# A change to a kernel

A Trainium2 kernel in Tile. Each change is traced through the code before it is run; then its result is given, and at the end why.

## The inputs

From the reference program:

~~~python
D_MODEL = 1024
BATCH = 1
SEQ = 1024
DEPTH = 1
MEM_LEN = 256
NORM_EPS = 1e-6
MASK_VALUE = -1e30
TINY = 1e-30
HG_HEADS = 4
HG_DK = 128
HG_DV = 128
HG_WIDTH = HG_HEADS * HG_DK
HG_VWIDTH = HG_HEADS * HG_DV
HG_CHUNK = 64
DA_HEADS = 4
DA_DK = 64
DA_DV = 2 * DA_DK
DA_WIDTH = DA_HEADS * 2 * DA_DK
DA_VWIDTH = DA_HEADS * DA_DV
Q_BLOCK = 128
ALIBI_MAX_BIAS = 8.0
RW_HEADS = 8
RW_HEAD = 64
RW_WIDTH = RW_HEADS * RW_HEAD
RW_DECAY_RANK = 64
RW_A_RANK = 64
RW_GATE_RANK = 128
RW_COLS = 3 * RW_WIDTH + RW_DECAY_RANK + RW_A_RANK + RW_GATE_RANK
RW_GN_EPS = 64e-5
RW_SPLITS = (RW_WIDTH, 2 * RW_WIDTH, 3 * RW_WIDTH, 3 * RW_WIDTH + RW_DECAY_RANK,
             3 * RW_WIDTH + RW_DECAY_RANK + RW_A_RANK)
N_BRANCH = 3
BRANCH_WIDTH = 512
OFF_HG_F = HG_WIDTH
OFF_HG_I = 2 * HG_WIDTH
OFF_HG_G = OFF_HG_I + HG_VWIDTH
OFF_DA_Q = OFF_HG_G + HG_VWIDTH
OFF_DA_K = OFF_DA_Q + DA_WIDTH
OFF_DA_V = OFF_DA_K + DA_WIDTH
OFF_RW = OFF_DA_V + DA_VWIDTH
XA_HEADS = 4
D_FF = 2816
~~~

The reference program's inputs, by name, type and shape:

~~~text
x: float32 [1, 1024, 1024]
mem: float32 [1, 256, 1024]
norm_mix_g: float32 [1, 1024]
w_in: float32 [1, 1024, 8448]
b_gate: float32 [1, 3072]
hgrn_lb_param: float32 [1, 512]
hgrn_norm_g: float32 [1, 512]
diff_lambda: float32 [1, 4, 64]
diff_subln_g: float32 [1, 128]
rwkv_mu: float32 [1, 1792]
rwkv_w0: float32 [1, 512]
rwkv_w_up: float32 [1, 64, 512]
rwkv_a0: float32 [1, 512]
rwkv_a_up: float32 [1, 64, 512]
rwkv_g_up: float32 [1, 128, 512]
rwkv_k_k: float32 [1, 512]
rwkv_k_a: float32 [1, 512]
rwkv_r_k: float32 [1, 8, 64]
rwkv_ln_g: float32 [1, 512]
rwkv_ln_b: float32 [1, 512]
w_branch: float32 [1, 3, 512, 1024]
w_out: float32 [1, 1024, 1024]
norm_xa_g: float32 [1, 1024]
norm_mem_g: float32 [1, 1024]
xa_wq: float32 [1, 1024, 1024]
xa_wkv: float32 [1, 1024, 2048]
xa_wo: float32 [1, 1024, 1024]
norm_ffn_g: float32 [1, 1024]
ffn_w_up: float32 [1, 1024, 5632]
ffn_conv_w: float32 [1, 3, 2816]
ffn_conv_b: float32 [1, 2816]
ffn_w_down: float32 [1, 2816, 1024]
final_norm_g: float32 [1024]
~~~

## The kernel

This version passes the check below. Parts that the changes do not touch are left out, as marked.

~~~python
import itertools
import math
from contextlib import ExitStack
import numpy as np
import concourse.bacc as _bacc
import concourse.bass as bass
import concourse.tile as tile
from concourse import mybir
from concourse.bass_utils import run_bass_kernel_spmd
F32 = mybir.dt.float32
F32R = mybir.dt.float32r
U8 = mybir.dt.uint8
# ... lines 13 to 17 left out
P = 128
S = 1024
DM = 1024
NK = 8
OFF_HG, OFF_DA, OFF_RW, OFF_GATE, N_IN = 0, 2048, 3584, 5376, 8448
D_FF = 2816
NFF = 22
N = dict(turn=5, up=5, g=7, ss=12, b=8, pa=8, m1=8, g1=12, pk=5, pr=4, R=5, TA=5, M=5, Y=5, c=2, out=7, code=72, cg=36,
# ... lines 26 to 77 left out
class K:
    def __init__(self, tc, I, ctx):
        self.tc, self.nc, self.I, self.ctx = tc, tc.nc, I, ctx
    def setup(self):
        nc, tc, I, ctx = self.nc, self.tc, self.I, self.ctx
        cp = self.cp = ctx.enter_context(tc.tile_pool(name="consts", bufs=1, side="right"))
# ... lines 84 to 101 left out
    def open_w(self, ctx):
        self.wp = ctx.enter_context(self.tc.tile_pool(name="w", bufs=2))
    def wsplit(self, src, pool=None):
        nc, wp = self.nc, pool or self.wp
        shape = list(src.shape)
        raw = (self.rawp or self.wp).tile(shape, F32, tag="raw", name="raw")
        nc.sync.dma_start(out=raw, in_=src)
        hi = wp.tile(shape, F32R, tag="whi", name="whi")
        lo = wp.tile(shape, F32R, tag="wlo", name="wlo")
        nc.scalar.copy(out=hi, in_=raw)
        self.nsplit = getattr(self, "nsplit", 0) + 1
        eng = nc.vector if self.nsplit % self.lo_dve == 0 else nc.gpsimd
        eng.tensor_tensor(out=lo, in0=raw, in1=hi.bitcast(F32), op=ALU.subtract)
        return hi, lo
    def job(self, src, evac, xhi, xlo, nk=NK, late=False):
        nc = self.nc
        hi, lo = self.wsplit(src)
        ps = self.dps.tile([P, 1024], F32, tag="d", name="ps_d")
        order = [(k, h) for h in range(2) for k in range(nk)] if late else [(k, h) for k in range(nk) for h in range(2)]
        for n, (k, h) in enumerate(order):
            o = ps[:, 512 * h:512 * h + 512]
            nc.tensor.matmul(o, lhsT=hi[:, k, :], rhs=xhi(k, h), start=(k == 0), stop=False)
            yield
            nc.tensor.matmul(o, lhsT=hi[:, k, :], rhs=xlo(k, h), start=False, stop=False)
            yield
            nc.tensor.matmul(o, lhsT=lo[:, k, :], rhs=xhi(k, h), start=False, stop=(k == nk - 1))
            if n == 2 * nk - 1:
                evac(ps)
# ... lines 130 to 135 left out
    stream = iter(())
    fed = 0
    def feed(self, n, after):
        with self.tc.issue_after(after.ins):
            for _ in range(n):
                next(self.stream, None)
        self.fed += n
    def upto(self, n):
        while self.fed < n:
            next(self.stream, None)
            self.fed += 1
    def fill(self, n):
        for _ in range(n):
            next(self.stream, None)
# ... lines 150 to 153 left out
    def make_hT(self, pool, xp):
        nc = self.nc
        self.hT = [[pool.tile([P, NK, 512], F32R, name=f"hT{p}{h}") for h in range(2)] for p in ("hi", "lo")]
# ... lines 157 to 172 left out
    def rwkv(self, o_dram, gate_jobs):
        nc, tc, I = self.nc, self.tc, self.I
        V, A, G, T = nc.vector, nc.scalar, nc.gpsimd, nc.tensor
        with ExitStack() as ctx:
            sp = ctx.enter_context(tc.tile_pool(name="rws", bufs=1))
            bp = ctx.enter_context(tc.tile_pool(name="rwb", bufs=1))
            dp = ctx.enter_context(tc.tile_pool(name="rwd", bufs=2, space=bass.MemoryType.DRAM))
            cps = ctx.enter_context(tc.tile_pool(name="rwc", bufs=2, space=PSUM))
            mask = sp.tile([P, P], F32, name="rwmask")
            nc.sync.dma_start(out=mask, in_=I["c_rwmask"])
            ones = sp.tile([P, 1], F32, name="ones")
            G.memset(ones, 1.0)
            ind = sp.tile([P, 2], F32, name="ind")
            nc.sync.dma_start(out=ind, in_=I["c_ind"])
            blk = sp.tile([P, P], F32, name="blk")
            nc.sync.dma_start(out=blk, in_=I["c_blk"])
            idd = sp.tile([P, 64], F32, name="idd")
            V.tensor_copy(out=idd[0:64, :], in_=self.ident[0:64, 0:64])
            V.tensor_copy(out=idd[64:128, :], in_=self.ident[64:128, 64:128])
            TT = sp.tile([P, 16, 64], F32, name="TT")
            G.memset(TT, 0.0)
            d = sp.tile([P, 38], F32, name="rwpar")
# ... lines 195 to 204 left out
            def tl(tag, shape=None, bufs=1, dt=F32):
                return bp.tile(shape or [P, S], dt, tag=tag, name=tag, bufs=bufs)
            def zjob(c0, mi, out):
                def evac(ps):
                    t1 = tl("t1", [P, S + 1])
                    V.memset(t1[:, 0:1], 0.0)
                    A.activation(out=t1[:, 1:], in_=ps, func=AF.Identity, scale=self.pc("rwkv_mu", mi))
                    V.scalar_tensor_tensor(out=out(), in0=ps, scalar=omu[:, mi:mi + 1], in1=t1[:, 0:S], op0=ALU.mult, op1=ALU.add)
                yield from self.job(self.w_in(OFF_RW + c0), evac, self.hhi, self.hlo)
# ... lines 214 to 216 left out
            nbank = itertools.count()
            def bank(nm):
                if next(nbank) % 2:
# ... lines 220 to 225 left out
            def turn(src, dst, g0=0, g1=2, n=None, scale=None):
                for g in range(g0, g1):
# ... lines 228 to 232 left out
                    for e in range(2):
                        for c2 in range(2):
# ... lines 235 to 240 left out
                            else:
                                A.copy(out=o, in_=ps4[hv[c2], :, e, :])
            wa_dram = dp.tile([2, 4, P, S], F32, name="wa_dram", bufs=1)
            g_dram = dp.tile([4, P, S], F32, name="g_dram", bufs=1)
# ... lines 245 to 250 left out
            def codes():
                wus = tl("AR", [P, 2, 2, 512], bufs=2, dt=F32R)
                wuh, wul = wus[:, 0], wus[:, 1]
                A.copy(out=wuh, in_=wu)
                V.tensor_tensor(out=wul, in0=wu, in1=wuh.bitcast(F32), op=ALU.subtract)
                wdad = tl("Y")
                zshift(1536, 12, wdad)
                A.activation(out=wdad[0:64, :], in_=wdad[0:64, :], func=AF.Tanh)
                xs = tl("E", [P, 2, S], dt=F32R)
                for j, (a, b) in enumerate(((hv[0], hv[1]), (hv[1], hv[0]))):
                    A.copy(out=xs[a, j, :], in_=wdad[a, :])
                    V.tensor_tensor(out=xs[b, j, :], in0=wdad[a, :], in1=xs[a, j, :].bitcast(F32), op=ALU.subtract)
# ... lines 263 to 274 left out
            def code_gates():
# ... lines 276 to 281 left out
                for p in range(4):
                    g_ = tl(("Y", "Vt")[p % 2])
                    for hs in halves:
# ... lines 285 to 287 left out
                        A.copy(out=g_[:, hs], in_=ps)
                    nc.sync.dma_start(out=g_dram[p], in_=g_)
            Z = [{} for _ in range(4)]
# ... lines 291 to 300 left out
            def pre_k(p):
                pp = slice(p, p + 1)
                W = Z[p]
                k_ = W["k"]
# ... lines 305 to 311 left out
                gam = W["gam"] = tl("gam", [P, 16, 65])
# ... lines 313 to 316 left out
                gC = W["gC"] = tl("gC", [P, 16], bufs=2)
# ... lines 318 to 320 left out
                AR = W["AR"] = tl("AR", [P, 2, 16, 64], bufs=2)
                V.scalar_tensor_tensor(out=AR[:, 0], in0=ch(k_), scalar=nkk[:, pp], in1=gam[:, :, 0:64], op0=ALU.mult, op1=ALU.mult)
                B, Kt = W["B"], W["K"] = tl("B", [P, 16, 64], bufs=2), tl("Kt", [P, 16, 64], bufs=2)
# ... lines 324 to 330 left out
                rc, rinv = W["rc"], W["rinv"] = tl("rc", [P, 8, 2], bufs=2), tl("rinv", [P, 16], bufs=2)
# ... lines 332 to 334 left out
                for e in range(2):
                    for c2 in range(2):
                        A.copy(out=rinv[hv[e], c2::2], in_=rc[hv[c2], :, e])
                A.activation(out=tha, in_=tha, func=AF.Identity, scale=hka[:, pp], bias=cka[:, pp])
                V.tensor_tensor(out=k_, in0=k_, in1=tha, op=ALU.mult)
                ma = mid_a(p, W)
                next(ma)
# ... lines 342 to 344 left out
            def pre_rv(p):
                W = Z[p]
                k_, r_, v_, gam, AR = (W[n] for n in ("k", "r", "v", "gam", "AR"))
                V.tensor_tensor(out=AR[:, 1], in0=ch(r_), in1=gam[:, :, 1:65], op=ALU.mult)
                V.scalar_tensor_tensor(out=r_, in0=r_, scalar=self.pc("rwkv_r_k", p), in1=k_, op0=ALU.mult, op1=ALU.mult)
                bonus = W["bonus"] = dp.tile([P, S], F32, tag="bonus", name="bonus")
# ... lines 351 to 357 left out
            def mid_a(p, W):
                AR, B, rinv = W["AR"], W["B"], W["rinv"]
# ... lines 360 to 373 left out
                D, Q, X = tl("thw", [64, 32, 32]), tl("tha", [64, 32, 32]), tl("tmpa", [64, 1024])
                nc.sync.dma_start(out=D, in_=scr.rearrange("e b c i t -> (e b c) i t"))
                nc.sync.dma_start(out=Q.rearrange("p i t -> p (i t)"), in_=I["c_eye32"].to_broadcast([64, 1024]))
                for i in range(31):
                    n, m = i + 1, 31 - i
                    x3 = X[:, 0:n * m].rearrange("p (a b) -> p a b", b=m)
# ... lines 380 to 399 left out
                self.feed(N["m1"], i)
                for a in (0, 64):
                    A.copy(out=M1[a + 32:a + 64], in_=ps3[a + 32:a + 64])
# ... lines 403 to 409 left out
                for a in (0, 64):
                    A.copy(out=TT[a:a + 32, :, 32:64], in_=ps3[a:a + 32])
            def mid_b(p, W):
                AR, B, Kt, v_, rc, rinv = (W[n] for n in ("AR", "B", "K", "v", "rc", "rinv"))
                Vt, Ktt = W["V"], W["Kt"] = tl("Vt", [P, 16, 64]), tl("Ktt", [P, 16, 64])
                E = W["E"] = tl("E", [P, 16, 320])
# ... lines 416 to 438 left out
            def mid_c(p, W):
                AR, E, Vt = (W[n] for n in ("AR", "E", "V"))
                ARc = AR.rearrange("p j c t -> p c j t")
                for g in range(2):
# ... lines 443 to 446 left out
                    A.copy(out=E[:, 8 * g:8 * g + 8, 192:256], in_=ps.rearrange("p (c t) -> p c t", t=64))
                for g in range(4):
# ... lines 449 to 452 left out
                    A.copy(out=E[:, 4 * g:4 * g + 4, 128:256], in_=ps.rearrange("p (j t) -> p j t", t=128))
# ... lines 454 to 460 left out
            def chain(p, W):
                AR, E, Vt, Ktt, gC = (W[n] for n in ("AR", "E", "V", "Kt", "gC"))
                S_ = W["Y"] = tl("Y", [P, 16, 64])
                def outputs(g):
# ... lines 465 to 471 left out
                    self.feed(N["Y"], i)
                    A.copy(out=S_[:, 8 * g:8 * g + 8, :], in_=ps.rearrange("p (c t) -> p c t", t=64))
# ... lines 474 to 484 left out
            def out(p, W):
                for g in range(2):
                    self.fill(N["out"])
                    Y = W["Y"][:, 8 * g:8 * g + 8, :]
                    hs = halves[g]
                    st, st2 = tl("gst", [P, 8]), tl("gst2", [P, 8])
                    V.tensor_reduce(out=st, in_=Y, op=ALU.add, axis=AX.X)
                    G.tensor_scalar(out=st, in0=st, scalar1=-1.0 / 64, scalar2=None, op0=ALU.mult)
                    V.tensor_tensor(out=Y, in0=Y, in1=st.unsqueeze(2).to_broadcast([P, 8, 64]), op=ALU.add)
                    yq = tl("o2", [P, 8, 64])
                    A.activation(out=yq, in_=Y, func=AF.Square)
                    V.tensor_reduce(out=st2, in_=yq, op=ALU.add, axis=AX.X)
                    G.tensor_scalar(out=st2, in0=st2, scalar1=1.0 / 64, scalar2=64e-5, op0=ALU.mult, op1=ALU.add)
                    G.tensor_tensor(out=st2, in0=st2, in1=self.mhalf[:, 0:8], op=ALU.pow)
                    V.tensor_tensor(out=Y, in0=Y, in1=st2.unsqueeze(2).to_broadcast([P, 8, 64]), op=ALU.mult)
                    bv = tl("o1", [P, 512])
                    nc.sync.dma_start(out=bv, in_=W["bonus"][:, hs])
                    o = tl("o2", [P, 512])
                    turn(Y, ch(o), g, g + 1)
# ... lines 504 to 514 left out
            next(co)
            run(zj(0, "k"))
            self.stream = itertools.chain(zj(0, "r"), zj(0, "v"))
# ... lines 518 to 521 left out
            next(pk)
# ... lines 523 to 525 left out
            self.stream = itertools.chain(zj(1, "k"), self.stream)
            self.fill(48)
            run(pk)
            for p in range(4):
                W = Z[p]
                mb = mid_b(p, W)
                next(mb)
                if p < 3:
# ... lines 534 to 536 left out
                    next(pk)
                    self.drain()
                    self.stream = itertools.chain(zj(p + 1, "r"), zj(p + 1, "v"), gates(GB))
                    self.fed = 0
                else:
                    self.stream = itertools.chain(self.stream, gates(GC))
                run(mb)
                mid_c(p, W)
                chain(p, W)
                if p < 3:
                    self.upto(96)
                    pre_rv(p + 1)
                    if p < 2:
                        self.stream = itertools.chain(zj(p + 2, "k"), self.stream)
                out(p, W)
# ... lines 552 to 555 left out
    def gate_jobs(self, pool, th_dram, js):
# ... lines 557 to 560 left out
        for j in js:
            def evac(ps, j=j):
                th = pool.tile([P, S], F32, tag="th", name="th", bufs=1)
                nc.scalar.activation(out=th, in_=ps, func=AF.Tanh, scale=0.5, bias=self.hb[:, j:j + 1])
                nc.sync.dma_start(out=th_dram[j], in_=th)
            yield from self.job(self.w_in(OFF_GATE + P * j), evac, self.hhi, self.hlo)
# ... lines 567 to 569 left out
    def diff_setup(self, sp, tp):
        nc, I = self.nc, self.I
        V, A, G, T = nc.vector, nc.scalar, nc.gpsimd, nc.tensor
# ... lines 573 to 576 left out
        G.tensor_tensor(out=l2, in0=lam[:, 0::2, :], in1=lam[:, 1::2, :], op=ALU.mult)
        ls = tp.tile([P, 2], F32, name="ls")
        V.tensor_reduce(out=ls, in_=l2, op=ALU.add, axis=AX.X)
        A.activation(out=ls, in_=ls, func=AF.Exp)
        self.nlam = sp.tile([P, 1], F32, name="nlam")
        V.tensor_tensor(out=self.nlam, in0=ls[:, 1:2], in1=ls[:, 0:1], op=ALU.subtract)
        V.tensor_scalar(out=self.nlam, in0=self.nlam, scalar1=-0.2, scalar2=None, op0=ALU.add)
        self.subg = sp.tile([P, 1], F32, name="subg")
        G.tensor_scalar(out=self.subg, in0=self.pc("diff_subln_g"), scalar1=0.8, scalar2=None, op0=ALU.mult)
    def diff_dense(self, bp, h):
        nc = self.nc
        V, A = nc.vector, nc.scalar
        hv = (slice(0, 64), slice(64, 128))
        def tl(tag, shape=None, dt=F32R):
            return bp.tile(shape or [P, S], dt, tag=tag, name=tag, bufs=1)
        def queries(ps):
            Q2 = self.da["Q2"] = tl("a_q", [P, 2, S])
            for c in range(2):
                A.activation(out=Q2[hv[c], c, :], in_=ps[hv[c]], func=AF.Copy, scale=0.125)
                V.scalar_tensor_tensor(out=Q2[hv[1 - c], c, :], in0=ps[hv[c]], scalar=0.125, in1=Q2[hv[c], c, :].bitcast(F32),
                                       op0=ALU.mult, op1=ALU.subtract)
        def keys(ps):
            K2, Kl = self.da["K2"], self.da["Kl"] = tl("a_k", [P, 2, S]), tl("a_kl", [P, 2, S])
            for c in range(2):
                for e in range(2):
                    A.copy(out=K2[hv[e], c, :], in_=ps[hv[c]])
                for e in range(2):
                    V.tensor_tensor(out=Kl[hv[e], c, :], in0=ps[hv[c]], in1=K2[hv[c], c, :].bitcast(F32), op=ALU.subtract)
        def values(ps):
            vT = self.da["vT"] = tl("a_vT", dt=F32)
            A.copy(out=vT, in_=ps)
# ... lines 608 to 610 left out
    def diff_head(self, bp, pps, h, o_dram):
        nc, I = self.nc, self.I
        V, A, G, T = nc.vector, nc.scalar, nc.gpsimd, nc.tensor
        hv = (slice(0, 64), slice(64, 128))
        Q2, K2, Kl, vT = (self.da[n] for n in ("Q2", "K2", "Kl", "vT"))
        def tl(tag, shape=None, bufs=1, dt=F32):
            return bp.tile(shape or [P, S], dt, tag=tag, name=tag, bufs=bufs)
# ... lines 618 to 620 left out
        for g in range(2):
# ... lines 622 to 624 left out
            A.copy(out=Vt[:, 4 * g:4 * g + 4, :], in_=ps.rearrange("p (j v) -> p j v", v=P))
        O = tl("a_O", [P, 8, P])
        for j in range(8):
# ... lines 628 to 643 left out
            if n > 512:
                V.tensor_reduce(out=nm, in_=mx, op=ALU.max, axis=AX.X)
# ... lines 646 to 656 left out
            for g in range(0, j + 1, 4):
# ... lines 658 to 662 left out
                A.copy(out=aT[:, g:g + m, :], in_=ps[:, 0:P * m].rearrange("p (i q) -> p i q", q=P))
# ... lines 664 to 669 left out
        A.activation(out=sq, in_=O.rearrange("p j v -> p (j v)"), func=AF.Square)
        ss = tl("a_ss", [P, 8])
        V.tensor_reduce(out=ss, in_=sq.rearrange("p (j v) -> p j v", v=P), op=ALU.add, axis=AX.X)
        G.tensor_scalar(out=ss, in0=ss, scalar1=1.0 / P, scalar2=1e-6, op0=ALU.mult, op1=ALU.add)
        G.tensor_tensor(out=ss, in0=ss, in1=self.mhalf[:, 0:8], op=ALU.pow)
        G.tensor_tensor(out=O, in0=O, in1=ss.unsqueeze(2).to_broadcast([P, 8, P]), op=ALU.mult)
# ... lines 676 to 682 left out
    def hgrn_setup(self, sp, tp):
        nc, I = self.nc, self.I
        V, A, G, T = nc.vector, nc.scalar, nc.gpsimd, nc.tensor
        p_ = self.pcs("hgrn_lb_param")
        e = tp.tile([P, 4], F32, name="lb_e")
        G.tensor_tensor(out=e, in0=p_, in1=p_, op=ALU.subtract)
        A.activation(out=e, in_=e, func=AF.Exp)
        r = tp.tile([P, 4], F32, name="lb_r")
        V.reciprocal(out=r, in_=e)
        V.tensor_tensor(out=e, in0=e, in1=r, op=ALU.mult)
        self.lb = sp.tile([P, 4], F32, name="lb")
        V.tensor_tensor(out=self.lb, in0=e, in1=e, op=ALU.subtract)
        self.olb = sp.tile([P, 4], F32, name="olb")
        V.tensor_scalar(out=self.olb, in0=self.lb, scalar1=-1.0, scalar2=1.0, op0=ALU.mult, op1=ALU.add)
        self.hgn = sp.tile([P, 4], F32, name="hgn")
        G.tensor_scalar(out=self.hgn, in0=self.pcs("hgrn_norm_g"), scalar1=0.5, scalar2=None, op0=ALU.mult)
        self.reset128 = sp.tile([P, S], BF16, name="reset128")
        G.memset(self.reset128, 1.0)
        G.memset(self.reset128[:, 0::128], 0.0)
        self.lvl = sp.tile([P, 8, P], U8, name="lvl")
        lvf = tp.tile([P, 8, P], F32, name="lvf")
        nc.sync.dma_start(out=lvf, in_=I["c_lvl"])
        V.tensor_copy(out=self.lvl, in_=lvf)
    def hgrn_dense(self, bp, h):
        nc = self.nc
        V, A = nc.vector, nc.scalar
        hh = slice(h, h + 1)
        def tl(tag):
            return bp.tile([P, S], F32, tag=tag, name=tag, bufs=1)
        def forget(ps):
# ... lines 713 to 720 left out
            V.tensor_tensor(out=b, in0=e, in1=L, op=ALU.subtract)
            V.tensor_scalar(out=b, in0=b, scalar1=math.log(1e-30), scalar2=None, op0=ALU.max)
            V.tensor_tensor_scan(out=b, data0=self.reset128, data1=b, initial=0.0, op0=ALU.mult, op1=ALU.add)
            V.tensor_tensor(out=k_, in0=x, in1=L, op=ALU.subtract)
# ... lines 725 to 730 left out
        def values(ps):
            vT = self.hg["vT"] = tl("h_x")
            A.copy(out=vT, in_=ps)
# ... lines 734 to 736 left out
    def hgrn_gate(self, bp, h):
        nc = self.nc
        def gate(ps):
            sg = self.hg["sg"] = bp.tile([P, S], F32, tag="h_ke", name="h_ke", bufs=1)
# ... lines 741 to 743 left out
    def hgrn_head(self, bp, pps, h, o_dram, stream):
        nc, I = self.nc, self.I
        V, A, G, T = nc.vector, nc.scalar, nc.gpsimd, nc.tensor
        hh = slice(h, h + 1)
        b, k_, q_, vT = (self.hg[n] for n in ("b", "k", "q", "vT"))
        def tl(tag, shape=None, bufs=1, dt=F32):
            return bp.tile(shape or [P, S], dt, tag=tag, name=tag, bufs=bufs)
        Vt = tl("h_V", [P, 8, P])
        for g in range(2):
# ... lines 753 to 755 left out
            A.copy(out=Vt[:, 4 * g:4 * g + 4, :], in_=ps.rearrange("p (j v) -> p j v", v=P))
        b3 = b.rearrange("p (c t) -> p c t", t=P)
        qe, ke, el = tl("h_qe"), tl("h_ke"), tl("h_el", [P, 8])
        A.activation(out=qe, in_=b, func=AF.Exp)
        V.tensor_copy(out=el, in_=qe[:, 127::128])
        G.tensor_tensor(out=qe, in0=qe, in1=q_, op=ALU.mult)
        G.tensor_tensor(out=ke.rearrange("p (c t) -> p c t", t=P), in0=b3[:, :, 127:128].to_broadcast([P, 8, P]), in1=b3, op=ALU.subtract)
        A.activation(out=ke, in_=ke, func=AF.Exp)
        V.tensor_tensor(out=ke, in0=ke, in1=k_, op=ALU.mult)
        kt = tl("h_L", [P, 8, P])
        for g in range(2):
# ... lines 767 to 769 left out
            A.copy(out=kt[:, 4 * g:4 * g + 4, :], in_=ps.rearrange("p (j v) -> p j v", v=P))
# ... lines 771 to 785 left out
        for li, hl in enumerate((64, 32, 16, 8, 4, 2, 1, 0)):
            if hl:
# ... lines 788 to 792 left out
                G.tensor_tensor(out=M4[:, :, 0, :], in0=mid, in1=b4[:, :, 0, :], op=ALU.subtract)
                G.tensor_tensor(out=M4[:, :, 1, :], in0=b4[:, :, 1, :], in1=mid, op=ALU.subtract)
# ... lines 795 to 839 left out
        A.activation(out=sq, in_=O.rearrange("p j v -> p (j v)"), func=AF.Square)
        ss = tl("h_ss", [P, 8])
        V.tensor_reduce(out=ss, in_=sq.rearrange("p (j v) -> p j v", v=P), op=ALU.add, axis=AX.X)
        G.tensor_scalar(out=ss, in0=ss, scalar1=1.0 / P, scalar2=1e-6, op0=ALU.mult, op1=ALU.add)
        G.tensor_tensor(out=ss, in0=ss, in1=self.mhalf[:, 0:8], op=ALU.pow)
        V.tensor_tensor(out=O, in0=O, in1=ss.unsqueeze(2).to_broadcast([P, 8, P]), op=ALU.mult)
# ... lines 846 to 855 left out
    def attn_mixers(self, o_da, o_hg, fill, tail):
        tc = self.tc
        with ExitStack() as ctx:
            sp = ctx.enter_context(tc.tile_pool(name="mxs", bufs=1))
            with tc.tile_pool(name="mxt", bufs=1) as tp:
                self.diff_setup(sp, tp)
                self.hgrn_setup(sp, tp)
# ... lines 863 to 868 left out
            for h in range(4):
                a, b = n + ND_AT[h], n + ND_AT[h] + NG_AT[h]
                self.stream = itertools.chain(self.hgrn_dense(hp, h), fill(range(n, a)))
                self.diff_head(ap, pps, h, o_da)
                self.drain()
                more = (self.diff_dense(ap, h + 1), fill(range(a, b))) if h < 3 else (fill(range(a, b)), tail)
                self.hgrn_head(hp, pps, h, o_hg, itertools.chain(self.hgrn_gate(hp, h), *more))
# ... lines 876 to 878 left out
    def memory(self, qk_dram, vo_dram, xp, side):
        nc, tc, I = self.nc, self.tc, self.I
        V, A, G, T = nc.vector, nc.scalar, nc.gpsimd, nc.tensor
        with ExitStack() as ctx:
            sp = ctx.enter_context(tc.tile_pool(name="mem", bufs=1))
            bp = ctx.enter_context(tc.tile_pool(name="memb", bufs=2))
            self.rawp = ctx.enter_context(tc.tile_pool(name="memr", bufs=4))
            wp = ctx.enter_context(tc.tile_pool(name="memw", bufs=3))
            kp = ctx.enter_context(tc.tile_pool(name="memp", bufs=2, space=PSUM))
            mT = [sp.tile([P, NK, 256], F32R, name=f"mT{n}") for n in ("hi", "lo")]
# ... lines 889 to 896 left out
            for h in range(4):
                kv = [bp.tile([P, 4, 256], F32R, tag=f"kv{n}", name=f"kv{n}") for n in ("hi", "lo")]
                for m in range(4):
                    hi, lo = self.wsplit(I["t_kv"][8 * (m // 2) + 2 * h + m % 2], wp)
                    ps = kp.tile([P, 512], F32, tag="kv", name="ps_kv")
                    o = ps[:, 0:256]
                    for k in range(NK):
                        T.matmul(o, lhsT=hi[:, k, :], rhs=mT[0][:, k, :], start=(k == 0), stop=False)
                        T.matmul(o, lhsT=hi[:, k, :], rhs=mT[1][:, k, :], start=False, stop=False)
                        T.matmul(o, lhsT=lo[:, k, :], rhs=mT[0][:, k, :], start=False, stop=(k == NK - 1))
                    A.copy(out=kv[0][:, m, :], in_=o)
                    V.tensor_tensor(out=kv[1][:, m, :], in0=o, in1=kv[0][:, m, :].bitcast(F32), op=ALU.subtract)
                    next(side, None)
                wt = [self.wsplit(I["t_wq"][256 * h + P * d:256 * h + P * d + P, :], wp) for d in range(2)]
# ... lines 911 to 926 left out
                for t in range(2):
# ... lines 928 to 937 left out
                    A.copy(out=vo, in_=ps)
                    nc.sync.dma_start(out=vo_dram[h, :, :, t, :].rearrange("c p n -> p c n"),
                                      in_=vo.rearrange("p (c n) -> p c n", n=512))
            for _ in side:
                pass
            self.rawp, self.lo_dve = None, 2
    def tokmajor(self, src, xt, evac):
        nc = self.nc
        for h, c in [(h, c) for h in range(2) for c in range(2)]:
# ... lines 947 to 952 left out
            for kq in range(4):
                hi, lo = self.wsplit(src[kq, c], self.w2 if kq % 2 else None)
                for i in range(4):
                    for k in (2 * kq, 2 * kq + 1):
                        xh, xl = (blk(xt[a][h], k // 4)[:, k % 4, P * i:P * i + P] for a in range(2))
                        for n, (x, w) in enumerate(((xh, hi), (xh, lo), (xl, hi))):
                            nc.tensor.matmul(ps[i], lhsT=x, rhs=w[:, k % 2, :], start=(k == 0 and n == 0), stop=(k == NK - 1 and n == 2))
                    if kq == 3:
                        evac(c, 4 * h + i, ps[i])
    def gain(self, pool, src, bufs=1):
# ... lines 963 to 988 left out
    def to_T(self, xn, T2, i, gs=(0, 1)):
        nc = self.nc
        ts = slice(P * (i % 4), P * (i % 4) + P)
        for g in gs:
# ... lines 993 to 996 left out
            hi, lo = (blk(T2[a][i // 4], g)[:, :, ts] for a in range(2))
            nc.scalar.copy(out=hi, in_=p3)
            nc.vector.tensor_tensor(out=lo, in0=p3, in1=hi.bitcast(F32), op=ALU.subtract)
    def halves(self, nm):
        return [[[self.quad(f"{nm}{p}{h}") for g in range(2)] for h in range(2)] for p in ("hi", "lo")]
    def quad(self, nm, dt=F32R, shape=(P, 4, 512)):
        return self.actp.tile(list(shape), dt, tag="act", name=nm)
    def branch(self, o, pool=None):
        nc = self.nc
        parts = ohi, olo = [], []
        for g in range(2):
            raw = None if pool else self.quad("oraw", F32, (P, 2, S))
            for t, nm in ((ohi, "ohi"), (olo, "olo")):
                t.append(pool.tile([P, 2, S], F32R, tag=f"{nm}{g}", name=nm) if pool else self.quad(nm, shape=(P, 2, S)))
            for k in range(2):
                x = self.wp.tile([P, S], F32, tag="raw", name="oraw") if pool else raw[:, k, :]
                nc.sync.dma_start(out=x, in_=o[2 * g + k])
                nc.scalar.copy(out=ohi[g][:, k, :], in_=x)
                nc.vector.tensor_tensor(out=olo[g][:, k, :], in0=x, in1=ohi[g][:, k, :].bitcast(F32), op=ALU.subtract)
        return parts
    def merge(self, n, th_dram, pool, parts, mT=None):
        nc, I = self.nc, self.I
        V, A, G = nc.vector, nc.scalar, nc.gpsimd
        first = not hasattr(self, "acc")
        if first:
            self.acc = [self.res.tile([P, S], F32, tag=f"r{m}", name="acc") for m in range(NK)]
        ohi, olo = parts
        for m, acc in enumerate(self.acc):
            th = pool.tile([P, S], F32, tag="mth", name="mth")
            nc.sync.dma_start(out=th, in_=th_dram[8 * n + m])
            def evac(ps, m=m, acc=acc, th=th):
# ... lines 1028 to 1032 left out
                if mT is not None:
                    for h in range(2):
                        a = acc[:, 512 * h:512 * h + 512]
                        hi, lo = (blk(mT[p][h], m // 4)[:, m % 4, :] for p in range(2))
                        A.activation(out=hi, in_=a, func=AF.Copy, scale=0.5)
                        V.scalar_tensor_tensor(out=lo, in0=a, scalar=0.5, in1=hi.bitcast(F32), op0=ALU.mult, op1=ALU.subtract)
            yield from self.job(I["t_br"][n, m], evac, lambda k, h: ohi[k // 2][:, k % 2, 512 * h:512 * h + 512],
                                lambda k, h: olo[k // 2][:, k % 2, 512 * h:512 * h + 512], nk=4)
    def trunk(self, mT, qk_dram, vo_dram, x2_dram, bp):
        nc, tc, I = self.nc, self.tc, self.I
        V, A, G, T = nc.vector, nc.scalar, nc.gpsimd, nc.tensor
        xr = []
        for i in range(8):
            xr.append(self.res.tile([P, DM], F32, tag=f"r{i}", name="xr"))
            nc.sync.dma_start(out=xr[i], in_=I["x"][0, P * i:P * i + P, :])
        def resid(nm, g, T2):
            def f(c, i, o):
                xs = xr[i][:, 512 * c:512 * c + 512]
                V.tensor_tensor(out=xs, in0=o, in1=xs, op=ALU.add)
                if c == 1:
                    xn = bp.tile([P, DM], F32, tag="xn", name="xn", bufs=2)
                    self.norm_g(bp, xr[i], g, xn)
                    self.to_T(xn, T2, i)
# ... lines 1056 to 1060 left out
        def soft(c, i, o):
            nm, z = (self.tiny.tile([P, 2], F32, tag=t, name=t, bufs=3) for t in ("s_nm", "s_z"))
            V.tensor_reduce(out=nm, in_=o.rearrange("p (h n) -> p h n", n=256), op=ALU.max, axis=AX.X)
# ... lines 1064 to 1077 left out
            hi, lo = (blk(pT[a][i // 4], c)[:, :, ts] for a in range(2))
            A.copy(out=hi, in_=p3)
            V.tensor_tensor(out=lo, in0=p3, in1=hi.bitcast(F32), op=ALU.subtract)
        self.tokmajor(qk_dram, h2, soft)
        g3 = self.gain(bp, I["norm_ffn_g"])
        X, xk, held = {}, [], []
        def form(n, x, i):
            if n not in X:
                X[n] = [self.quad(f"{n}{p}") for p in ("hi", "lo")]
# ... lines 1087 to 1091 left out
            hi, lo = (x[:, :, ts] for x in X[n])
            A.copy(out=hi, in_=p3)
            V.tensor_tensor(out=lo, in0=p3, in1=hi.bitcast(F32), op=ALU.subtract)
        def last(c, i, o):
            xs = xr[i][:, 512 * c:512 * c + 512]
# ... lines 1097 to 1099 left out
            nc.sync.dma_start(out=x2_dram[i], in_=xr[i])
            if i % 2 == 0 and i < 4:
                xk.append(self.quad("xk", F32, (P, 2, DM)))
            xn = xk[i // 2][:, i % 2, :] if i < 4 else self.res.tile([P, DM], F32, tag=f"r{i - 4}", name="xn")
            self.norm_g(bp, xr[i], g3, xn)
            x1, x2 = xn[:, 0:512], xn[:, 512:1024]
            if i < 4:
                form("B11", x1, i)
                form("B21", x2, i)
# ... lines 1109 to 1112 left out
            V.tensor_tensor(out=t1, in0=x1, in1=t1, op=ALU.subtract)
            V.tensor_tensor(out=t2, in0=x2, in1=t1, op=ALU.subtract)
            G.tensor_tensor(out=t4, in0=t4, in1=t2, op=ALU.subtract)
            G.tensor_tensor(out=x1, in0=x2, in1=x1, op=ALU.subtract)
            for n, x in (("T2", t2), ("T1", t1), ("T4", t4)):
# ... lines 1118 to 1120 left out
        for n in range(2):
            for i, *x in held:
                form(("T3", "B22")[n], x[n], i)
        return X
    def left(self, r1, r2, which, sp):
        nc = self.nc
        V, A, G = nc.vector, nc.scalar, nc.gpsimd
        q = {f"A{n}{k + 1}": r[:, 4 * k:4 * k + 4, :] for n, r in ((1, r1), (2, r2)) if r is not None for k in range(2)}
        sums = {"S1": ("A21", "A22", ALU.add), "S2": ("S1", "A11", ALU.subtract), "S3": ("A11", "A21", ALU.subtract),
                "S4": ("A12", "S2", ALU.subtract)}
        def get(n):
            if n not in q:
                a, b, op = sums[n]
                a, b = get(a), get(b)
                q[n] = sp.tile([P, 4, P], F32, tag=n, name=n, bufs=2 if n in ("S1", "S2") else 1)
                G.tensor_tensor(out=q[n], in0=a, in1=b, op=op)
            return q[n]
        for n in which:
            x = get(n)
            self.nform = getattr(self, "nform", 0) + 1
            f = self.wp.tile([P, 2, 4, P], F32R, tag=("whi", "wlo")[self.nform % 2], name="wf")
            A.copy(out=f[:, 0], in_=x)
            (V if self.nform % 2 else G).tensor_tensor(out=f[:, 1], in0=x, in1=f[:, 0].bitcast(F32), op=ALU.subtract)
            yield f
    def prod(self, ps, f, x, start, stop):
        n = 0
        for k in range(4):
            for a, b in ((0, 0), (0, 1), (1, 0)):
                self.nc.tensor.matmul(ps, lhsT=f[:, a, k, :], rhs=x[b][:, k, :], start=(start and n == 0), stop=(stop and n == 11),
                                      skip_group_check=not start)
                n += 1
    def ffn_up(self, X, act, sums, part, spill):
        nc, tc, I = self.nc, self.tc, self.I
        V, A, G, T = nc.vector, nc.scalar, nc.gpsimd, nc.tensor
        with tc.tile_pool(name="up", bufs=1) as sp:
            col = lambda j, f: self.pc("ffn_conv_w", NFF * j + f) if j < 3 else self.pc("ffn_conv_b", f)
            nraw = itertools.count()
            u = sp.tile([P, S + 2], F32, name="u")
            G.memset(u[:, 0:2], 0.0)
            ne = part.shape[1]
            def load(m, bufs=6):
                n = next(nraw) % bufs
                r = self.wp.tile([P, NK, P], F32, tag="raw", name="raw") if n < 2 else \
                    self.res.tile([P, NK, P], F32, tag=f"r{n + 6 - bufs}", name="raw")
                nc.sync.dma_start(out=r, in_=I["t_up"][m])
                return r
            def copy(nm, src):
                s1 = sp.tile([P, 512], F32, tag="s1", name=nm, bufs=3)
                A.copy(out=s1, in_=src)
                return s1
            def bank(f):
                return self.tps.tile([P, 512], F32, tag="t", name="ps_a") if f % 2 == 0 else \
                    self.dps.tile([P, 1024], F32, tag="d", name="ps_a")[:, 0:512]
            def ahead(f):
                forms, a = self.left(load(f, 4), None, ("A11", "A12"), sp), bank(f)
                self.prod(a, next(forms), X["B11"], True, True)
                nc.sync.dma_start(out=part[0, f], in_=copy("s1", a))
                yield
                self.prod(a, next(forms), X["B21"], False, True)
                c = spill.tile([P, 512], F32, tag="acr", name="c11")
                A.copy(out=c, in_=a)
                nc.sync.dma_start(out=part[1, f], in_=c)
                yield
            def pair(f, rs):
                forms = self.left(*rs, ("S2", "S3", "S1", "A22", "S4") if f < ne else ("A11", "S2", "S3", "S1", "A12", "A22", "S4"), sp)
                if f < ne:
                    s1 = sp.tile([P, 512], F32, tag="s1", name="s1", bufs=3)
                    nc.sync.dma_start(out=s1, in_=part[0, f])
                else:
                    a = self.tps.tile([P, 512], F32, tag="t", name="ps_a")
                    self.prod(a, next(forms), X["B11"], True, True)
                    s1 = copy("s1", a)
                if f < ne:
                    nc.sync.dma_start(out=u[:, 2:514], in_=part[1, f])
                vt = self.res.tile([P, S], F32, tag=f"r{6 + f % 2}", name="vt")
                b = self.mps.tile([P, 512], F32, tag="m", name="ps_b2")
                cd = self.dps.tile([P, 1024], F32, tag="d", name="ps_cd")
                c, d = cd[:, 0:512], cd[:, 512:1024]
                u2, u3 = (sp.tile([P, 512], F32, tag=t, name=t) for t in ("u2", "u3"))
                self.prod(b, next(forms), X["T2"], True, True)
                V.tensor_tensor(out=u2, in0=b, in1=s1, op=ALU.add)
                self.prod(c, next(forms), X["T3"], True, True)
                V.tensor_tensor(out=u3, in0=c, in1=u2, op=ALU.add)
                self.prod(d, next(forms), X["T1"], True, True)
                V.tensor_tensor(out=vt[:, 512:1024], in0=d, in1=u3, op=ALU.add)
                if f >= ne:
                    self.prod(a, next(forms), X["B21"], False, True)
                    A.copy(out=u[:, 2:514], in_=a)
                self.prod(c, next(forms), X["T4"], False, True)
                V.tensor_tensor(out=vt[:, 0:512], in0=c, in1=u2, op=ALU.add)
                self.prod(d, next(forms), X["B22"], False, True)
                V.tensor_tensor(out=u[:, 514:1026], in0=d, in1=u2, op=ALU.add)
                y = self.res.tile([P, S], F32, tag=f"r{f % 2}", name="y")
                A.activation(out=y, in_=u[:, 2:], func=AF.Identity, scale=col(2, f), bias=col(3, f))
                V.scalar_tensor_tensor(out=y, in0=u[:, 1:S + 1], scalar=col(1, f), in1=y, op0=ALU.mult, op1=ALU.add)
                V.scalar_tensor_tensor(out=y, in0=u[:, 0:S], scalar=col(0, f), in1=y, op0=ALU.mult, op1=ALU.add)
                A.activation(out=y, in_=y, func=AF.Silu)
                V.tensor_tensor(out=y, in0=y, in1=vt, op=ALU.mult)
                q = nc.gpsimd if f >= NFF - 2 else nc.sync
                if f % 2 == 0:
                    V.tensor_tensor(out=y[:, 512:1024], in0=y[:, 0:512], in1=y[:, 512:1024], op=ALU.subtract)
                    even.append(y)
# ... lines 1223 to 1230 stand in the diff
                    for n, x in enumerate((s2, s1, s4)):
                        q.dma_start(out=sums[n, f // 2], in_=x)
            even = []
            prev = None
            for f in range(ne):
                g = ahead(f)
                next(g)
                if prev is not None:
                    next(prev)
                prev = g
            next(prev)
            rs = [load(0), load(NFF)]
            for f in range(NFF):
                nx = [load(f + 1), load(NFF + f + 1)] if f + 1 < NFF else None
                pair(f, rs)
                rs = nx
    def ffn_down(self, act, sums, x2_dram, out, spill):
        nc, tc, I = self.nc, self.tc, self.I
        V, A, G, T = nc.vector, nc.scalar, nc.gpsimd, nc.tensor
        NJ = NFF // 2
        with tc.tile_pool(name="down", bufs=1) as sp:
            g4 = self.gain(sp, I["final_norm_g"].unsqueeze(0))
            fins = [sp.tile([P, DM], F32, name=f"fin{n}") for n in range(2)]
            sp.tile([P, 128], F32, name="room")
            lo, hi = slice(0, 512), slice(512, 1024)
            last = {}
            def behind(n, f):
                with tc.issue_after(last[n].ins) if n in last else ExitStack():
                    last[n] = f()
            left = {"A11": lambda j: act[2 * j, :, lo], "S3": lambda j: act[2 * j, :, hi], "A12": lambda j: act[2 * j + 1, :, lo],
                    "A22": lambda j: act[2 * j + 1, :, hi], "S2": lambda j: sums[0, j], "S1": lambda j: sums[1, j],
                    "S4": lambda j: sums[2, j]}
            sums_r = {"T3": (1, 3, 1, ALU.subtract), "T2": (1, 1, 0, ALU.add), "T1": (0, 3, 1, ALU.subtract), "T4": (2, 2, 1, ALU.subtract)}
            W, ns = [], itertools.count()
            def load(j, b):
                f, h = 2 * j + b // 2, b % 2
                behind("load", lambda: nc.sync.dma_start(out=W[j][:, b, :], in_=I["ffn_w_down"][0, P * f:P * f + P, 512 * h:512 * h + 512]))
# ... lines 1268 to 1292 stand in the diff
                    for h in held:
                        mm(ps, h, (t,), onto)
                    if evac:
                        evac(t, ps[t])
            def mm(ps, h, ts, onto):
                j, a, w = h
                for t in ts:
                    for n, (p, q) in enumerate(((0, 0), (0, 1), (1, 0))):
                        T.matmul(ps[t], lhsT=a[:, p, P * t:P * t + P], rhs=w[:, q, :], start=(not onto and j == 0 and n == 0),
                                 stop=(j == NJ - 1 and n == 2), skip_group_check=onto)
            def banks(n):
                if n:
                    d = [self.dps.tile([P, 1024], F32, tag="d", name="ps_dn") for _ in range(2)]
                    return [x[:, c] for x in d for c in (lo, hi)]
                return [p.tile([P, 512], F32, tag=t, name="ps_dn") for p, t in ((self.mps, "m"), (self.tps, "t")) for _ in range(2)]
            al = range(NJ)
            X, Y = banks(0), banks(1)
            for j in al:
# ... lines 1311 to 1317 stand in the diff
            for i in range(4):
                behind("load", lambda: nc.sync.dma_start(out=xr[i], in_=x2_dram[i]))
            m2 = self.tiny.tile([P, 4, 2], F32, tag="n_m2", name="m2")
            ms = [m2[:, t, :] for t in range(4)]
            def add(i, c, x):
                V.tensor_tensor(out=xr[i][:, c], in0=x, in1=xr[i][:, c], op=ALU.add)
            def c11(t, ps):
# ... lines 1325 to 1352 stand in the diff
    b.setup()
    dr = ctx.enter_context(tc.tile_pool(name="dram", bufs=1, space=bass.MemoryType.DRAM))
    o_dram = dr.tile([3, 4, P, S], F32, name="o_dram")
    th = dr.tile([24, P, S], F32, name="th_dram")
    qk = dr.tile([4, 2, P, 2, 512], F32, name="qk_dram")
    vo = dr.tile([4, 2, P, 2, 512], F32, name="vo_dram")
    b.tiny = ctx.enter_context(tc.tile_pool(name="tiny", bufs=1))
    b.tiny.tile([P, 8], F32, name="base")
    b.open_w(ctx)
    c1, c3 = ExitStack(), ExitStack()
    ctx.enter_context(tc.tile_pool(name="top", bufs=1, side="right")).tile([P, 16], F32, name="top")
    gp = c1.enter_context(tc.tile_pool(name="gp", bufs=1, side="right"))
    hp = c1.enter_context(tc.tile_pool(name="hT", bufs=1, side="right"))
    with tc.tile_pool(name="xin", bufs=1) as xp:
        b.memory(qk, vo, xp, b.make_hT(hp, xp))
    b.rwkv(o_dram[2], lambda js: b.gate_jobs(gp, th, js))
    def tail():
        c1.close()
        b.res = ctx.enter_context(tc.tile_pool(name="res", bufs=1, side="right"))
        mg = c3.enter_context(tc.tile_pool(name="mg", bufs=1, side="right"))
        yield from b.merge(2, th, mg, b.branch(o_dram[2], mg))
    b.attn_mixers(o_dram[1], o_dram[0], lambda n: b.gate_jobs(gp, th, n), tail())
    b.actp = ctx.enter_context(tc.tile_pool(name="act", bufs=14))
    p1 = b.branch(o_dram[1])
    b.drain()
    c3.close()
    p0 = b.branch(o_dram[0])
    with tc.tile_pool(name="mgt", bufs=2) as mg:
        for _ in b.merge(1, th, mg, p1):
            pass
        mT = b.halves("mT")
        for _ in b.merge(0, th, mg, p0, mT):
            pass
    x2 = dr.tile([8, P, DM], F32, name="x2_dram")
    act = dr.tile([NFF, P, S], F32, name="act_dram")
    with ExitStack() as c2:
        b.tps = c2.enter_context(tc.tile_pool(name="tps2", bufs=1, space=PSUM))
        b.w2 = c2.enter_context(tc.tile_pool(name="w2", bufs=2))
        bp = c2.enter_context(tc.tile_pool(name="trunk", bufs=1))
        b.lo_dve = 1
        X = b.trunk(mT, qk, vo, x2, bp)
        b.lo_dve = 2
    b.tps = ctx.enter_context(tc.tile_pool(name="tps", bufs=2, space=PSUM))
    part = dr.tile([2, 6, P, 512], F32, name="part_dram")
    spill = ctx.enter_context(tc.tile_pool(name="spill", bufs=4))
    sums = dr.tile([3, NFF // 2, P, 512], F32, name="sums_dram")
    b.ffn_up(X, act, sums, part, spill)
    b.ffn_down(act, sums, x2, O["out"], spill)
ARGS = ("x", "mem", "norm_mix_g", "w_in", "b_gate", "hgrn_lb_param", "hgrn_norm_g", "diff_lambda", "diff_subln_g", "rwkv_mu",
        "rwkv_w0", "rwkv_w_up", "rwkv_a0", "rwkv_a_up", "rwkv_g_up", "rwkv_k_k", "rwkv_k_a", "rwkv_r_k", "rwkv_ln_g", "rwkv_ln_b",
        "w_branch", "w_out", "norm_xa_g", "norm_mem_g", "xa_wq", "xa_wkv", "xa_wo", "norm_ffn_g", "ffn_w_up", "ffn_conv_w",
        "ffn_conv_b", "ffn_w_down", "final_norm_g")
NATURAL = ("x", "mem", "norm_mix_g", "norm_mem_g", "diff_lambda", "rwkv_w_up", "rwkv_a_up", "rwkv_g_up", "norm_xa_g", "xa_wo", "norm_ffn_g",
           "ffn_w_down", "final_norm_g")
def build(shapes):
    nc = _bacc.Bacc("TRN2", target_bir_lowering=False, num_devices=1)
    I = {n: nc.dram_tensor(n, list(s), mybir.dt.from_np(d), kind="ExternalInput").ap() for n, s, d in shapes}
    O = {"out": nc.dram_tensor("out_0_dram", [1, S, DM], F32, kind="ExternalOutput").ap()}
    with tile.TileContext(nc, schedule_with_timeline_sim=True) as tc:
        with ExitStack() as ctx:
            program(tc, I, O, ctx)
    if not nc.is_finalized():
        nc.finalize()
    return nc
def kernel(**inputs):
    ins = layout(inputs)
    nc = build([(n, a.shape, a.dtype) for n, a in ins.items()])
    r = run_bass_kernel_spmd(nc, [ins], core_ids=[0])
    return r.results[0]["out_0_dram"]
~~~

## The check

Each version is built for the chip and then run in the instruction-level simulator with its race detector on. The run must end, and the outputs must be finite and agree with the reference within bounds. A version can fail by a data race, a semaphore race, a deadlock, NaN or inf, wrong values, a read of memory that it has not written, or a refusal by the build. The simulator fills memory that was never written with NaN and refuses most reads of bytes that still belong to an earlier tile. Tile gives a tile its slot at its first write; tiles of one tag take their slots in the order in which the code first writes them, while other ready work may be reordered; a deadlock over slots is found when the kernel is built.

## Change 1, to the kernel above

~~~diff
--- before.py
+++ after.py
@@ -1223,8 +1223,11 @@
                 q.dma_start(out=act[f], in_=y)
                 if f % 2:
                     e = even.pop()
-                    s2, s1, s4 = (self.res.tile([P, S], F32, tag=f"r{2 + n}", name="asum")[:, 0:512] if f == NFF - 1 else
-                                  spill.tile([P, 512], F32, tag="acr", name="asum") for n in range(3))
+                    if f < NFF - 1:
+                        s2, s1, s4 = (spill.tile([P, 512], F32, tag="acr", name="asum") for n in range(3))
+                    else:
+                        t = [self.wp.tile([P, 2, 512], F32, tag="raw", name="asum") for n in range(2)]
+                        s2, s1, s4 = t[0][:, 0], t[0][:, 1], t[1][:, 0]
                     V.tensor_tensor(out=s2, in0=y[:, 512:1024], in1=e[:, 512:1024], op=ALU.subtract)
                     G.tensor_tensor(out=s4, in0=y[:, 0:512], in1=s2, op=ALU.subtract)
                     G.tensor_tensor(out=s1, in0=e[:, 0:512], in1=s2, op=ALU.add)
@@ -1268,25 +1271,30 @@
             def forms(l, r, j):
                 x = spill.tile([P, 512], F32, tag="acr", name="acr")
                 behind("load", lambda: nc.sync.dma_start(out=x, in_=left[l](j)))
-                if r in sums_r:
-                    o, a, b, op = sums_r[r]
-                    behind("V", lambda: V.tensor_tensor(out=W[j][:, o, :], in0=W[j][:, a, :], in1=W[j][:, b, :], op=op))
-                else:
-                    o = ("B11", "B12", "B21", "B22").index(r)
-                y = W[j][:, o, :]
-                w = sp.tile([P, 2, 512], F32R, tag="wd", name="wd", bufs=4)
-                a = self.wp.tile([P, 2, 512], F32R, tag=("whi", "wlo")[next(ns) % 2], name="ap")
+                y = W[j][:, sums_r[r][0] if r in sums_r else ("B11", "B12", "B21", "B22").index(r), :]
+                n = next(ns)
+                w = sp.tile([P, 2, 512], F32R, tag="wd", name="wd", bufs=4) if n >= NJ else \
+                    self.res.tile([P, 2, 512], F32R, tag=f"r{2 + n % 4}", name="wd")
+                a = self.wp.tile([P, 2, 512], F32R, tag=("whi", "wlo")[n % 2], name="ap")
                 for t, z in ((a, x), (w, y)):
                     A.copy(out=t[:, 0], in_=z)
                     behind("V", lambda: V.tensor_tensor(out=t[:, 1], in0=z, in1=t[:, 0].bitcast(F32), op=ALU.subtract))
                 return a, w
-            def product(ps, l, r, onto, fetch=(), tail=0, evac=None):
+            def rsum(r, j):
+                o, a, b, op = sums_r[r]
+                behind("V", lambda: V.tensor_tensor(out=W[j][:, o, :], in0=W[j][:, a, :], in1=W[j][:, b, :], op=op))
+            def product(ps, l, r, onto, fetch=(), tail=0, evac=None, rsums=None, side=()):
                 held = []
+                side = iter(side)
                 for j in range(NJ):
+                    if rsums:
+                        rsum(rsums, j)
                     for d, b, js in fetch:
                         if j + d < NJ and j + d in js:
                             load(j + d, b)
                     held.append((j, *forms(l, r, j)))
+                    for f in itertools.islice(side, 2):
+                        f()
                     if j < NJ - tail:
                         mm(ps, held.pop(), range(4), onto)
                 for t in range(4):
@@ -1311,7 +1319,7 @@
                 W.append(self.quad("wdr", F32, (P, 4, 512)))
             m1, m7 = self.quad("m1", F32), self.quad("m7", F32)
             product(X, "A11", "B11", False, ((0, 0, al), (-2, 1, range(5))), evac=lambda t, ps: A.copy(out=m1[:, t, :], in_=ps))
-            product(Y, "S3", "T3", False, ((0, 3, al), (0, 1, range(5, NJ))), evac=lambda t, ps: A.copy(out=m7[:, t, :], in_=ps))
+            product(Y, "S3", "T3", False, ((0, 3, al), (0, 1, range(5, NJ))), evac=lambda t, ps: A.copy(out=m7[:, t, :], in_=ps), rsums="T3")
             xr = []
             for i in range(8):
                 xr.append(self.res.tile([P, DM], F32, tag=f"r{i}", name="xr"))
@@ -1325,28 +1333,29 @@
                 add(t, lo, ps)
                 y = fins[t % 2]
                 A.activation(out=y[:, lo], in_=xr[t][:, lo], func=AF.Square, accum_out=ms[t][:, 0:1])
-            product(X, "A12", "B21", True, ((0, 2, al),), evac=c11)
+            product(X, "A12", "B21", True, ((0, 2, al),), evac=c11, rsums="T2")
             for i in range(4, 8):
                 behind("load", lambda: nc.sync.dma_start(out=xr[i], in_=x2_dram[i]))
-            def u23(t, ps):
+            def u3(t, ps):
                 V.tensor_tensor(out=m1[:, t, :], in0=ps, in1=m1[:, t, :], op=ALU.add)
-                G.tensor_tensor(out=m7[:, t, :], in0=m1[:, t, :], in1=m7[:, t, :], op=ALU.subtract)
-                G.tensor_tensor(out=xr[t][:, hi], in0=m7[:, t, :], in1=xr[t][:, hi], op=ALU.add)
-                for c in (hi, lo):
-                    G.tensor_tensor(out=xr[4 + t][:, c], in0=m1[:, t, :], in1=xr[4 + t][:, c], op=ALU.add)
-            product(Y, "S2", "T2", True, evac=u23)
+            def op(o, a, b, op=ALU.add):
+                behind("V", lambda: V.tensor_tensor(out=o, in0=a, in1=b, op=op))
+            rows = [lambda t=t, c=c: op(xr[4 + t][:, c], m1[:, t, :], xr[4 + t][:, c]) for c in (hi, lo) for t in range(4)]
+            rows += [lambda t=t: op(m7[:, t, :], m1[:, t, :], m7[:, t, :], ALU.subtract) for t in range(4)]
+            last_rows = [lambda t=t: op(xr[t][:, hi], m7[:, t, :], xr[t][:, hi]) for t in range(4)]
+            product(Y, "S2", "T2", True, evac=u3, rsums="T1")
             X, Y = banks(0), banks(1)
-            product(X, "S1", "T1", False, evac=lambda t, ps: add(4 + t, hi, ps))
+            product(X, "S1", "T1", False, evac=lambda t, ps: add(4 + t, hi, ps), side=rows)
             def c21(t, ps):
                 add(4 + t, lo, ps)
                 y = fins[t % 2]
                 self.norm_out(sp, xr[4 + t], g4, y, out[0, P * (4 + t):P * (4 + t) + P, :])
-            product(Y, "A22", "T4", False, evac=c21)
+            product(Y, "A22", "T4", False, evac=c21, rsums="T4")
             def c12(t, ps):
                 add(t, hi, ps)
                 y = fins[t % 2]
                 self.norm_out(sp, xr[t], g4, y, out[0, P * t:P * t + P, :], ms[t])
-            product(X, "S4", "B22", True, tail=4, evac=c12)
+            product(X, "S4", "B22", True, tail=4, evac=c12, side=last_rows)
 def program(tc, I, O, ctx):
     nc = tc.nc
     b = K(tc, I, ctx)
~~~

### Trace

1. The hunks in order.
- Hunk 1 (`ffn_up`): at `f == 21` the three `asum` tiles move from `self.res` tags r2, r3, r4 to two `self.wp` tiles of tag `raw`. Other odd f keep `spill` tag `acr`.
- Hunk 2 (`forms`): the right-hand sum leaves `forms`. For n < 11, `w` goes to `self.res` tags r2..r5; later `w` tiles use `wd`. New `rsum(r, j)` works in place on `W[j]`. `product` gains `rsums` and `side`.
- Hunk 3: the S3/T3 product gets `rsums="T3"`.
- Hunk 4: T2 sums move into the A12/B21 product, T1 sums into S2/T2, and T4 sums stay with A22/T4. The evacuation `u23` becomes `u3`, and its Pool operations become Vector operations in `rows` and `last_rows`.

2. Hunk 1, size and lifetime. A `raw` tile is [P, NK, P] F32, 8*128*4 = 4096 bytes per partition. The new tile [P, 2, 512] is 2*512*4 = 4096 bytes, so the tag does not grow. `t[0]` holds s2 and s1, and `t[1][:, 0]` holds s4. Can a slot wait for ever? The last `load` calls are made at f = 20 for f = 21, and `pair(21)` has drawn all its forms before y is finished. The earlier raw readers therefore do not depend on `asum`, and both slots come free. Writers: s2 is written by V, then s4 and s1 by G, and the DMAs `q.dma_start(out=sums[n, f // 2], in_=x)` follow. This closes.

3. Hunk 2, the `w` tiles. In the first product, n = 0, 1, ..., 5, ..., 10 gives r2, r3, ..., r3, ..., r4. Each is 4096 bytes, the same as the [P, S] F32 tiles of those tags. Each is read only by `mm` of its own j, since `tail=0` pops `held` at once. The later `xr` tiles on r2..r5 follow those matmuls in code order. From n = 11 on the `wd` tag with 4 buffers is used. `tail=4` holds four pairs, j = 7..10, and needs four `wd` slots. The `a` side has `whi` and `wlo`, whose buffers total 4 at `bufs=2`, and `tail=4` holds four of them. This closes.

4. The layout of `W[j]`, needed for the sums. `load(j, b)` uses `f, h = 2 * j + b // 2, b % 2`, so plane 0 is B11, plane 1 is B12, plane 2 is B21 and plane 3 is B22. `sums_r["T3"] = (1, 3, 1, ALU.subtract)` means plane 1 = plane 3 - plane 1, or B22 - B12. T2 is plane 1 + plane 0. T1 is plane 3 - plane 1 with T2 in plane 1. T4 is plane 2 - plane 1.

5. Who writes plane 3 before T3 reads it? The first product fetches `((0, 0, al), (-2, 1, range(5)))`.
- At j = 0 it issues load(0, 0); the second entry gives -2, which is not in range(5).
- At j = 2 it issues load(2, 0) and load(0, 1).
- At j = 6 it issues load(6, 0) and load(4, 1).
- At j = 10 it issues load(10, 0) only, as 8 is not in range(5).
After the first product, plane 0 is loaded for all 11 tiles and plane 1 for tiles 0..4. Plane 3 is loaded for none. The S3/T3 product fetches `((0, 3, al), (0, 1, range(5, NJ)))`, so every plane 3 load belongs to it.

6. The order inside the new `product` at S3/T3, j = 0. The body begins

 `if rsums: rsum(rsums, j)`

and only then reaches `for d, b, js in fetch: ... load(j + d, b)`. With d = 0 the calls are: `V.tensor_tensor(out=W[0][:, 1, :], in0=W[0][:, 3, :], in1=W[0][:, 1, :])`, then load(0, 3), then `forms`. The old order was load(0, 3) first, with the sum inside `forms` after it.

Can the automatic dependencies put the load back in front? The read comes first in program order, so the later DMA into plane 3 is a write after a read and is held behind the sum. The edge points the wrong way. `behind("load", ...)` and `behind("V", ...)` chain only within their own lists and do not link the two.

7. What plane 3 holds at that moment. `W.append(self.quad("wdr", F32, (P, 4, 512)))` takes tag `act` with 14 buffers of 8192 bytes per partition. `X` in `ffn_up` holds seven forms (B11, B21, T2, T3, T1, T4, B22), each hi and lo, which makes 14 tiles. All 14 slots have therefore carried data of earlier tiles. Tile 0 takes its slot at load(0, 0), which writes only plane 0. Plane 1 arrives with load(0, 1), and plane 3 still has an earlier tile's bytes. The check refuses such a read. Had the bytes been clean, they would be NaN fill from memory never written.

8. Middle and last trips. At j = 5 the sum reads planes 3 and 1, and both are unloaded. After it, load(5, 3) and load(5, 1) run, and the latter overwrites the result with plain B12. At j = 10 the same holds. For j = 0..4 plane 1 is present but plane 3 is not. The fault occurs on every trip, so no schedule avoids it. Even without a refusal, tiles 5..10 would use B12 in place of T3.

9. The other `rsums`. T2 in A12/B21: plane 1 and plane 0 are loaded by then, and the product reads plane 2, which `(0, 2, al)` loads before `forms`. T1 in S2/T2: it writes plane 0 while `forms` reads plane 1, and B11 has already been used. T4 in A22/T4 writes plane 2 just before `forms` reads it; there is no fetch in that product. All three orders are right apart from the damage inherited through plane 1.

10. The `side` lists. `rows` has 8 + 4 = 12 entries, two per trip, so they are spent by j = 5 of 11. `last_rows` has 4, spent by j = 1. The lambdas bind `t` and `c` as defaults. `xr[4 + t]` has been loaded before S2/T2. `m7` takes m1 - m7 after `u3` has updated `m1`, and `c12` follows `last_rows`. The added operations are Vector operations with two SBUF inputs at partition 0, so the start quadrants agree and the hang that the Trainium skill's Vector engine page describes for differing quadrants does not apply. In `u3` one input is PSUM and the other SBUF, within the page's limit of one PSUM tensor input. This closes.

11. Ranking. The slot moves of hunks 1 and 2 and the side work close. The T3 sum reads plane 3 of `W[j]` before the DMA that fills it, on every trip and every schedule, beginning at j = 0. The wrong T3 values for j = 5..10 would come after that. The forecast is that the run stops at the first T3 sum, on bytes which the current tile never wrote.

Verdict before the run: it reads memory that it has not written, or goes out of bounds (chance of passing: 2 in 100).

### Result

The version read memory that it had not written, or went out of bounds.

~~~text
RuntimeError: Attempt to read data for sbuf tensor wdr_17575 (id: 1873) accessed memory that's potentially conflicting with
  - B11lo_13795 (line 1003, 
~~~

## Trying a fix

Steps 6 and 7 found this. wdr_17575 (id 1873) is a W tile. Plane 3 still belongs to B11lo_13795, whose line 1003 is quad's tile call; the message is cut there. The fetch must precede rsum; reordering product's body mends every rsums call.

~~~diff
--- before.py
+++ after.py
@@ -1288,9 +1288,9 @@
                 side = iter(side)
                 for j in range(NJ):
-                    if rsums:
-                        rsum(rsums, j)
                     for d, b, js in fetch:
                         if j + d < NJ and j + d in js:
                             load(j + d, b)
+                    if rsums:
+                        rsum(rsums, j)
                     held.append((j, *forms(l, r, j)))
                     for f in itertools.islice(side, 2):
~~~

For T3 every trip now issues load(j, 3), and for j = 5..10 load(j, 1), before the sum, so the sum waits for both writes. T2 needs planes 0 and 1, T1 planes 3 and 1, T4 planes 2 and 1, all filled by then. No tile is added. The remaining risk is a slot deadlock from the moved w and asum tiles, or an ordering fault in the side rows, which the early stop hid; their code order closes. Chance of passing: 90 in 100.

The patched version passed the check.

The run confirms that loading before summing cures the fault, and that the moved slots and `side` lists pass with it in the simulator; the patched version was not run on a chip. No hunk was tested alone. The early stop hid no slot deadlock in the unpatched version: such a deadlock is found when the kernel is built, and that version was built and stopped only in the simulator. "mends every rsums call" is false: only T3 was broken. T2's fetch fills plane 2, which its sum does not read; T1 and T4 have no fetch. No part is given up, and no other place needs mending.

## Why change 1 failed

Automatic dependencies follow program order: a load that stands after a sum and writes a plane that the sum reads waits for that sum and cannot feed it. The refused read, and the pass once the load stood first, bear this out. In the passing kernel the sum stood inside `forms`, called after the fetch loop.

A chip would meet the same fault (not run): by the code, plane 1 of tiles 0 to 4 would be stale bytes minus B12, and tiles 5 to 10 plain B12.

The trace in hindsight. The forecast was right, and by the real cause. Steps 5, 6 and 7 decided it and hold. Step 10 misplaces one source: the limit of one PSUM tensor input for a Vector instruction stands on the PSUM page of the Trainium skill, not on its Vector engine page; its conclusion about `u3` holds. Step 3 says that `w` is read only by `mm`; the subtraction in `forms` also reads its first half, which does not change the slot count. The second fault of step 8, B12 in place of T3 for tiles 5 to 10, is absent from the patched version. Its pass also settles, for the simulator and for the change as a whole, the slot moves and the `side` lists that steps 2, 3 and 10 closed.

To carry over. When a sum is moved among the loads that feed it, list the planes that it reads and check that the load of each stands before it in the code, in the same trip or earlier; between accesses of the same bytes that conflict, automatic dependencies keep the order that the code writes.
